# A change to a kernel

A Trainium2 kernel in raw Bass. Each change is traced through the code before it is run; then its result is given, and at the end why.

## The inputs

From the reference program:

~~~python
D_MODEL = 1024
BATCH = 1
SEQ = 512
DEPTH = 1
CONV_WIDTH = 512
CONV_KERNEL = 31
N_HEADS = 8
QK_NOPE_DIM = 64
QK_ROPE_DIM = 32
V_HEAD_DIM = 64
Q_LORA_RANK = 384
KV_LORA_RANK = 256
ROPE_THETA = 10000.0
Q_BLOCK = 128
QK_HEAD_DIM = QK_NOPE_DIM + QK_ROPE_DIM
MLA_WIDTH = N_HEADS * V_HEAD_DIM
D_FF = 2816
FFN_KERNEL = 3
N_BRANCHES = 2
NORM_EPS = 1e-6
IN_SPLITS = (2 * CONV_WIDTH, Q_LORA_RANK, KV_LORA_RANK, QK_ROPE_DIM, N_BRANCHES * D_MODEL)
D_IN = 2 * CONV_WIDTH + Q_LORA_RANK + KV_LORA_RANK + QK_ROPE_DIM + N_BRANCHES * D_MODEL
ATT_HEADS = 8
ATT_HEAD_DIM = 128
KV_LATENT = 256
IDX_HEADS = 8
IDX_DIM = 64
TOPK_MAX = 256
ATT_SCALE = ATT_HEAD_DIM ** -0.5
INDEX_SCALE = (IDX_HEADS ** -0.5) * (IDX_DIM ** -0.5)
DN_HEADS = 8
DN_DK = 128
DN_DV = 128
CONV_WIDTH_2 = 4
CHUNK = 64
N_GROUPS = 4
EXPERTS_PER_GROUP = 8
N_EXPERTS = N_GROUPS * EXPERTS_PER_GROUP
EXPERT_TOPK = 2
EXPERT_FF = 512
MOE_BLOCK = 128
LN_EPS = 1e-5
RMS_EPS = 1e-6
N_IN = sum(COL_SIZES)
def setup_inputs(seed=0):
    out = dict(first_inputs(seed))
    for name, value in second_inputs(seed + 1).items():
        if name != "x":
            out[name + "_2"] = value
    return out
def setup_inputs(seed=0):
    import zlib
    import numpy as np
    out = dict(_drawn_inputs(seed))
    spreads = {}
    factors = {'norm1_g': 4.662,
     'conv_dw_b': 3.056,
     'conv_ln_g': 4.217,
     'conv_ln_b': 4.872,
     'b_conv_out': 3.364,
     'q_norm_g': 8.0,
     'kv_norm_g': 8.0,
     'norm2_g': 3.224,
     'ffn_dw_b': 3.06,
     'b_ada_2': 3.941,
     'kv_norm_g_2': 8.0,
     'dn_norm_g_2': 26.552}
    for name, (base, spread) in spreads.items():
        noise = np.random.default_rng([zlib.crc32(name.encode()), seed]).standard_normal(out[name].shape)
        drawn = base * np.exp(spread * noise) if base else spread * noise
        out[name] = jnp.asarray(drawn.astype(out[name].dtype))
    for name, factor in factors.items():
        out[name] = (out[name] * factor).astype(out[name].dtype)
    return out
~~~

## The kernel

This version passes the check below. Parts that the changes do not touch are left out, as marked.

~~~python
from contextlib import ExitStack
import numpy as np
import concourse.bass as bass
from concourse import mybir
ACT = mybir.ActivationFunctionType
ALU = mybir.AluOpType
AX = mybir.AxisListType
F32 = mybir.dt.float32
I32 = mybir.dt.int32
U32 = mybir.dt.uint32
P = 128
S = 512
TT = S // P
D = 1024
DT = D // P
CW, CK = 512, 31
CT = CW // P
HPAD = CK // 2
H1, NOPE, ROPE, VD = 8, 64, 32, 64
QR, KVR = 384, 256
# ... lines 21 to 25 left out
EPS = 1e-6
# ... lines 27 to 32 left out
        self.emptied = {}
# ... lines 34 to 37 left out
        at = len(self.blocks)
# ... lines 39 to 43 left out
    def job(self, name, i, engine, blocks=None, shared=None):
        n = len(self.jobs)
        self.jobs.append((name, i, engine))
        self.number[name, i] = n
        self.count[engine] += 1
        self.emptied[name, i] = (engine, self.count[engine])
        if blocks is not None:
            at, many = self.weights(blocks), len(blocks)
        elif shared is not None:
            at, many = shared
        else:
            return
        self.first[name, i] = at
        for c in range(at // CHUNK, (at + many - 1) // CHUNK + 1):
            self.last_user[c] = n
def column_blocks(weight, rows, cols):
    return [(weight, k, cols) for k in range(rows // P)]
def span(a, n=P):
    return ("cols", a, n)
# ... lines 63 to 69 left out
def plan_first(p):
    kr = 2 * CW + QR + KVR
    g0 = kr + ROPE
    p.job("ss1", 0, "act")
    for t in range(CT):
        p.job("cgate", t, "act", column_blocks("w_in", D, span(CW + t * P)))
        p.job("cval", t, "dve", column_blocks("w_in", D, span(t * P)))
    for t in range(QR // P):
# ... lines 78 to 85 stand in the diff
        p.job("uq", h, "dve", column_blocks("w_uq", QR, ("rope", base, base + NOPE)))
    for i in range(H1 // 2):
# ... lines 88 to 98 left out
        if i >= 2:
            p.job("pv", i - 2, "dve")
# ... lines 101 to 111 stand in the diff
    p.job("ss2", 0, "act")
    for t in range(FT):
# ... lines 114 to 118 left out
def block_array(inputs, block):
# ... lines 120 to 122 left out
    name, k, cols = block
# ... lines 124 to 142 left out
        for j, at in enumerate((C_WI, C_A, C_B)):
# ... lines 144 to 154 left out
    for i, (w, tiles) in enumerate(((both[:, :D // 2], 4), (both[:, D // 2:], 4), (inputs["w_down_2"][0], 4))):
# ... lines 156 to 166 left out
VECS = {}
def vec_layout():
    at = 0
# ... lines 170 to 175 left out
        VECS[name] = (at, n)
# ... lines 177 to 181 left out
    def put(name, a):
        at, n = VECS[name]
        out[:, at:at + n] = a
# ... lines 185 to 204 left out
class Core:
    def __init__(self, nc, ctx, plan, args):
# ... lines 207 to 209 left out
        self.ps = ctx.enter_context(nc.psum_tensor("banks", [P, BANKS, 512], F32))
        self.ring = self.sb("ring", [P, RING, CHUNK * P])
# ... lines 212 to 218 stand in the diff
        self.route_w = self.sb("route_weights", [P, DT, NG + NE])
        self.route = self.view(RT_, ROUTE)
        rows = nc.dram_tensor("expert_rows", [NB * SLOTS, D], F32, kind="Internal").ap()
# ... lines 222 to 226 left out
    def sb(self, name, shape, dt=F32):
        return self.ctx.enter_context(self.nc.sbuf_tensor(name, shape, dt))
    def sem(self, name):
        if name not in self.sems:
            self.sems[name] = self.ctx.enter_context(self.nc.semaphore(name))
        return self.sems[name]
    def vec(self, name, i=0):
        at = VECS[name][0] + i
        return self.vecs[:, at:at + 1]
    def view(self, at, *shape):
        n = int(np.prod(shape))
        assert at + n <= ARENA, (at, n)
        v = self.arena[:, at:at + n]
        if len(shape) == 2:
            return v.rearrange("p (a b) -> p a b", a=shape[0])
        if len(shape) == 3:
            return v.rearrange("p (a b c) -> p a b c", a=shape[0], b=shape[1])
        return v
    def bank(self, name, i):
        return self.ps[:, self.plan.number[name, i] % BANKS, :]
    def reused(self, name, i):
        return self.plan.number[name, i] >= BANKS
    def bank_free(self, name, i):
        return self.put_away(*self.plan.jobs[self.plan.number[name, i] - BANKS][:2])
    def finished(self, name, i):
        return self.sem("job_done"), self.plan.number[name, i] + 1
    def put_away(self, name, i):
        who, value = self.plan.emptied[name, i]
        return self.sem("emptied_" + who), value
# ... lines 256 to 258 left out
    def weight(self, at, n=1):
        o = at % CHUNK * P
        return self.ring[:, at // CHUNK % RING, o:o + n * P]
    def emptied(self, who, name, i):
        self.given[who] += 1
        assert self.plan.emptied[name, i] == (who, self.given[who]), (name, i, who)
        return self.sem("emptied_" + who)
ARENA = 34936 + 64
X_, H_, BIG_ = 0, 4096, 8192
U_ = BIG_ + FT * S
CV_ = U_ + CT * (S + CK - 1)
C_ = CV_ + CT * S
SQ_ = C_ + 3072
RS_ = SQ_ + 4 * S
TAB_ = RS_ + S
TMP_ = TAB_ + S
O_ = TMP_ + 6 * S
SM_ = O_ + 2048
# ... lines 277 to 279 left out
            sp.wait_ge(c.sem("job_done"), c.plan.last_user[n - RING] + 1)
        sp.dma_start(c.ring[:, n % RING, :], c.args["stream"][n]).then_inc(c.sem(f"weights{n % RING}"), 16)
def first_pe(c, pe):
    x, h = c.view(X_, DT, S), c.view(H_, DT, S)
    qn, kvn = c.view(C_, 3, S), c.view(C_ + 3 * S, 2, S)
    qT, kT, v = c.view(BIG_, H1, S), c.view(BIG_ + 4096, H1, S), c.view(BIG_ + 8192, TT, S)
    sq = c.view(SQ_, 4, S)
    prob, probT = c.view(TMP_, 2, S), c.view(TMP_ + 2 * S, 2, TT, P)
    o, oT = c.view(O_, TT, S), c.view(C_, TT, S)
# ... lines 289 to 312 stand in the diff
    for t in range(CT):
        gemm("cgate", t, lambda k: h[:, k, :], DT)
        gemm("cval", t, lambda k: h[:, k, :], DT)
    for t in range(3):
# ... lines 317 to 328 stand in the diff
    for t in range(TT):
        pe.wait_ge(*c.bank_free("v", t))
        bank = c.bank("v", t)
# ... lines 332 to 335 left out
        m.then_inc(c.sem("job_done"), 1)
# ... lines 337 to 347 left out
                .then_inc(c.sem("job_done"), 1)
# ... lines 349 to 354 left out
            m.then_inc(c.sem("job_done"), 1)
# ... lines 356 to 364 left out
            m.then_inc(c.sem("job_done"), 1)
    for t in range(TT):
        pe.wait_ge(*c.bank_free("ot", t))
        bank = c.bank("ot", t)
# ... lines 369 to 371 left out
        m.then_inc(c.sem("job_done"), 1)
    pe.wait_ge(*c.bank_free("cmean", 0))
    bank = c.bank("cmean", 0)
    pe.wait_ge(c.sem("conv"), CT)
# ... lines 376 to 401 stand in the diff
    qT, kT, v = c.view(BIG_, H1, S), c.view(BIG_ + 4096, H1, S), c.view(BIG_ + 8192, TT, S)
    sq, tmp, rstd = c.view(SQ_, 4, S), c.view(TMP_, 6, S), c.view(RS_, S)
    prob, probT = c.view(TMP_, 2, S), c.view(TMP_ + 2 * S, 2, S)
    o, oT, cv = c.view(O_, TT, S), c.view(C_, TT, S), c.view(CV_, CT, S)
# ... lines 406 to 413 stand in the diff
                a.wait_ge(c.sem("squares_used"), used[0])
            a.activation(sq[:, k % 4, :], source(k), ACT.Square).then_inc(c.sem("squares"), 1)
        used[0] += tiles - 1 - max(tiles - 4, 0)
    def root(name, width, out=None):
        a.wait_ge(*c.finished(name, 0))
        bank = c.bank(name, 0)
        a.activation(rstd if out is None else out, bank, ACT.Sqrt, bias=eps, scale=1.0 / width) \
            .then_inc(c.emptied("act", name, 0), 1)
    a.wait_ge(c.sem("vectors"), 16)
    a.wait_ge(c.sem("constants"), 2)
# ... lines 424 to 429 left out
    for t in range(CT):
        a.wait_ge(*c.finished("cgate", t))
        bank = c.bank("cgate", t)
        if t >= 2:
            a.wait_ge(*c.put_away("cval", t - 2))
        a.activation(tmp[:, t % 2, :], bank, ACT.Sigmoid).then_inc(c.emptied("act", "cgate", t), 1)
    for t in range(3):
        a.wait_ge(*c.finished("qc", t))
        bank = c.bank("qc", t)
# ... lines 439 to 453 stand in the diff
        bank = c.bank("uq", i)
        a.activation(qT[0:NOPE, i, :], bank[0:NOPE], ACT.Copy, scale=(NOPE + ROPE) ** -0.5) \
# ... lines 456 to 458 left out
        bank = c.bank("uk", i)
# ... lines 460 to 463 left out
        bank = c.bank("v", t)
# ... lines 465 to 469 left out
    for i in range(n + 1):
        if i < n:
            a.wait_ge(*c.finished("sc", i))
            bank = c.bank("sc", i)
            a.wait_ge(c.sem("nmax"), i + 1)
            if i >= 2:
                a.wait_ge(*c.finished("pt", i - 2))
            a.activation(prob[:, i % 2, :], bank, ACT.Exp, bias=nmax[:, i % 4:i % 4 + 1],
                         accum_out=rsum[:, i % 4:i % 4 + 1]).then_inc(c.emptied("act", "sc", i), 1)
# ... lines 479 to 487 left out
        bank = c.bank("ot", t)
        a.activation(oT[:, :, t * P:(t + 1) * P], bank.rearrange("p (j q) -> p j q", j=TT), ACT.Copy) \
            .then_inc(c.emptied("act", "ot", t), 1)
    a.wait_ge(*c.finished("cmean", 0))
# ... lines 492 to 515 stand in the diff
        for j, name in enumerate(("fg", "fu")):
# ... lines 517 to 521 left out
            w = VECS["ffn_dw_w"][0] + 3 * f
            a.activation(tmp[:, 2 * (t % 2) + j, :], bank, ACT.Identity, bias=c.vec("ffn_dw_b", f),
# ... lines 524 to 530 stand in the diff
    x, h = c.view(X_, DT, S), c.view(H_, DT, S)
    qc, kvc, kr = c.view(C_, 3, S), c.view(C_ + 3 * S, 2, S), c.view(C_ + 5 * S, S)
    qT = c.view(BIG_, H1, S)
    u, cv = c.view(U_, CT, S + CK - 1), c.view(CV_, CT, S)
    tmp, rstd, tab = c.view(TMP_, 6, S), c.view(RS_, S), c.view(TAB_, S)
# ... lines 536 to 538 left out
    nmax, rsum, rinv = c.view(SM_, 4), c.view(SM_ + 4, 4), c.view(SM_ + 8, 4)
    def rows_times_root(out, source, gain, tiles, name, root):
        for k in range(tiles):
            v.scalar_tensor_tensor(out[:, k, :], source[:, k, :], c.vec(gain, k), root, ALU.mult, ALU.mult) \
                .then_inc(c.sem(name), 1)
    v.wait_ge(c.sem("vectors"), 16)
# ... lines 545 to 571 left out
        bank = c.bank("cval", t)
# ... lines 573 to 590 left out
    def rotate(bank, out, scale):
        v.scalar_tensor_tensor(out[64:96], bank[64:96], scale, tab[64:96], ALU.mult, ALU.mult)
        m = v.scalar_tensor_tensor(tmp[64:96, 5, :], bank[96:P], scale, tab[96:P], ALU.mult, ALU.mult)
        return m
# ... lines 595 to 609 stand in the diff
    rows_times_root(kvc, kvc, "kv_norm_g", 2, "kvn", rstd_kv)
    for i in range(H1):
        v.wait_ge(*c.finished("uq", i))
        bank = c.bank("uq", i)
# ... lines 614 to 625 left out
            v.tensor_reduce(nmax[:, i % 4:i % 4 + 1], bank, AX.X, ALU.max, negate=True).then_inc(c.sem("nmax"), 1)
# ... lines 627 to 658 left out
        bank = c.bank("co", t)
# ... lines 660 to 663 left out
        bank = c.bank("mo", t)
# ... lines 665 to 671 left out
        bank = c.bank("wo", t)
# ... lines 673 to 698 left out
    for t in range(DT):
        v.wait_ge(*c.finished("fd", t))
        bank = c.bank("fd", t)
        v.tensor_tensor(x[:, t, :], x[:, t, :], bank, ALU.add).then_inc(c.emptied("dve", "fd", t), 1)
# ... lines 703 to 708 stand in the diff
    g.wait_ge(c.sem("kr_turned"), 1)
# ... lines 710 to 717 left out
DH = 8
# ... lines 719 to 738 left out
def plan_second(p):
# ... lines 740 to 777 left out
    for t in range(TT):
# ... lines 779 to 800 left out
        for b in (2 * t, 2 * t + 1):
# ... lines 802 to 809 stand in the diff
        p.job("gd", t, "act", column_blocks(w, D, span(C_G + D + t * P)))
# ... lines 811 to 825 left out
QI_, KI_, CK_, MADD_ = B0, B0 + 2048, B0 + 2560, B0 + 3584
QA_, KH_, VH_ = B0 + 5632, B0 + 9728, B0 + 13824
Y_, YT_, PB_ = B0 + 17920, B0 + 19968, B0 + 24064
RS2_ = PB_ + 2048
Q_, K_, V_, BA_ = B0, B0 + 4096, B0 + 8192, B0 + 12288
QE_, ST_, MSK_ = BA_ + 8192, BA_ + 9216, BA_ + 10240
LN_ = Q_
# ... lines 833 to 838 stand in the diff
def sums(c, pe, name, tiles, source, counted, squares, used=True):
    pe.wait_ge(*c.bank_free(name[0], name[1]))
    bank = c.bank(name[0], name[1])
    for k in range(tiles):
        squares[0] += 1
        pe.wait_ge(c.sem(counted), squares[0])
        m = pe.matmul(bank, c.ones[:, :], source(k), start=k == 0, stop=k == tiles - 1)
        m.then_inc(c.sem("job_done") if k == tiles - 1 else c.sem("squares2_used"), 1)
def second_pe(c, pe):
    x, h = c.view(X_, DT, S), c.view(H_, DT, S)
    qi, ki, ck = c.view(QI_, 4, S), c.view(KI_, S), c.view(CK_, 2, S)
    qa, kh, vh = c.view(QA_, HA, S), c.view(KH_, HA, S), c.view(VH_, TT, D)
    y, prob, probT = c.view(Y_, 2, D), c.view(PB_, 2, S), c.view(PB_ + 1024, 2, TT, P)
    sq = c.view(Y_, 4, S)
# ... lines 853 to 870 stand in the diff
        pe.wait_ge(*c.bank_free("sm", t))
        bank = c.bank("sm", t)
        pe.wait_ge(*c.landed(c.plan.first["sm", t]))
# ... lines 874 to 876 left out
        m.then_inc(done, 1)
# ... lines 878 to 882 left out
        t, hd = 1 + i // IH, i % IH
        r = 64 * (hd % 2)
        pe.wait_ge(*c.bank_free("is", i))
        bank = c.bank("is", i)
# ... lines 887 to 897 left out
        bank = c.bank("vh", i)
# ... lines 899 to 904 left out
    for i in range(n + 2):
# ... lines 906 to 921 left out
        if i >= 2:
# ... lines 923 to 932 left out
            if hd == HA - 1:
                for f in range(2):
                    pe.wait_ge(*c.bank_free("y2", 2 * t + f))
# ... lines 936 to 940 left out
                    m.then_inc(done, 1)
# ... lines 942 to 948 stand in the diff
    pe.wait_ge(*c.bank_free("G", 0))
    bank = c.bank("G", 0)
# ... lines 951 to 954 left out
    m.then_inc(done, 1)
    q, k_, v_ = c.view(Q_, DH, S), c.view(K_, DH, S), c.view(V_, DH, S)
    st = c.view(ST_, DH, P)
    def arr(b, i):
        return c.view(BA_ + (b % 2) * 4096 + 512 * i, 4, P)
    def heads(b):
        return range(4 * (b % 2), 4 * (b % 2) + 4)
    def each(name, b, f):
        pe.wait_ge(*c.bank_free(name, b))
        bank = c.bank(name, b)
        for j, hd in enumerate(heads(b)):
            m = f(bank[:, j * P:(j + 1) * P], j, hd)
        m.then_inc(done, 1)
    def mm(out, lhsT, rhs, start=True, stop=True):
        return pe.matmul(out, lhsT, rhs, start=start, stop=stop)
    for t in range(TT):
# ... lines 971 to 983 stand in the diff
            each("la", b, lambda o, j, hd: pe.transpose(o, arr(b, 3)[:, j, :], c.ident[:, :]))
# ... lines 985 to 1003 left out
        for b in pair:
            pe.wait_ge(*c.put_away("w", b))
            if t:
                pe.wait_ge(*c.put_away("st", b - 2))
# ... lines 1008 to 1010 left out
        for b in pair:
# ... lines 1012 to 1031 stand in the diff
        gemm("wo2", t, lambda k: mg[:, k, :], DT)
    pe.wait_ge(*c.bank_free("lmean", 0))
    bank = c.bank("lmean", 0)
# ... lines 1035 to 1037 left out
    m.then_inc(done, 1)
# ... lines 1039 to 1043 left out
        bank = c.bank("rt", t)
# ... lines 1045 to 1052 left out
        bank = c.bank("ht", i)
# ... lines 1054 to 1061 left out
        bank = c.bank("rank", t)
# ... lines 1063 to 1067 left out
    bank = c.bank("total", 0)
# ... lines 1069 to 1074 left out
        bank = c.bank("xt", i)
# ... lines 1076 to 1078 left out
def second_act(c, a):
    x, h = c.view(X_, DT, S), c.view(H_, DT, S)
    qi, ki, ck = c.view(QI_, 4, S), c.view(KI_, S), c.view(CK_, 2, S)
    qa, kh, vh = c.view(QA_, HA, S), c.view(KH_, HA, S), c.view(VH_, TT, D)
    y, yT, prob, probT = c.view(Y_, 2, D), c.view(YT_, DT, S), c.view(PB_, 2, S), c.view(PB_ + 1024, 2, S)
    sq, sqb, relu = c.view(Y_, 4, S), c.view(BA_, 4, S), c.view(PB_, 4, S)
    rstd = c.view(RS2_, S)
    sm = c.small
    sem = c.sem
    def put(name, i, out, func=ACT.Copy, cols=512, **kw):
# ... lines 1089 to 1096 stand in the diff
    for t in range(TT):
        a.wait_ge(*c.finished("sm", t))
        bank = c.bank("sm", t)
        a.activation(tokens(sm, WI_S)[:, t, :], bank[:, 0:8], ACT.Copy, scale=INDEX_SCALE)
        a.activation(tokens(sm, ARAW_S)[:, t, :], bank[:, 8:16], ACT.Copy)
        a.activation(tokens(sm, BETA_S)[:, t, :], bank[:, 16:24], ACT.Sigmoid).then_inc(c.emptied("act", "sm", t), 1)
    for t in range(2):
        a.wait_ge(*c.finished("ck", t))
        bank = c.bank("ck", t)
        a.activation(sq[:, t, :], bank, ACT.Square).then_inc(sem("squares2"), 1)
# ... lines 1107 to 1119 left out
    araw, tmp, tmp2 = sm[:, ARAW_S:ARAW_S + 32], sm[:, TMP_S:TMP_S + 32], sm[:, TMP2_S:TMP2_S + 32]
    a.wait_ge(c.sem("a_abs"), 1)
    a.activation(tmp, tmp, ACT.Exp, scale=-1.0)
    a.drain()
    a.activation(tmp, tmp, ACT.Ln, bias=1.0)
# ... lines 1125 to 1146 left out
    qkv = c.view(Q_, 24, S)
    a.wait_ge(*c.put_away("o2", n - 1))
    for t in range(24):
        a.wait_ge(*c.finished("dc", t))
        bank = c.bank("dc", t)
# ... lines 1152 to 1169 stand in the diff
    a.drain()
    a.activation(sm[:, EG_S:EG_S + 32], sm[:, CUM_S:CUM_S + 32], ACT.Exp)
    a.activation(sm[:, EL_S:EL_S + 32], sm[:, LAST_S:LAST_S + 32], ACT.Exp)
    a.wait_ge(c.sem("g_tail"), 1)
    a.activation(sm[:, ET_S:ET_S + 32], sm[:, ET_S:ET_S + 32], ACT.Exp).then_inc(sem("g_exps"), 1)
    def arr(b, i):
        return c.view(BA_ + (b % 2) * 4096 + 512 * i, S)
    q = c.view(Q_, DH, S)
    for t in range(TT):
# ... lines 1179 to 1190 left out
            put("u", b, arr(b, 3))
        for b in pair:
# ... lines 1193 to 1211 stand in the diff
            a.wait_ge(*c.put_away("ba", t - 2))
        put("ga", t, gate[:, t % 2, :], ACT.Sigmoid)
# ... lines 1214 to 1216 left out
    mean, rs, sql = c.view(LN_ + 2048, S), c.view(LN_ + 2560, S), c.view(LN_, 4, S)
# ... lines 1218 to 1222 left out
        a.activation(sql[:, k % 4, :], x[:, k, :], ACT.Square).then_inc(sem("squares2"), 1)
# ... lines 1224 to 1236 left out
def second_dve(c, v):
    x, h = c.view(X_, DT, S), c.view(H_, DT, S)
    ck, madd = c.view(CK_, 2, S), c.view(MADD_, TT, S)
    y, prob = c.view(Y_, 2, D), c.view(PB_, 2, S)
# ... lines 1241 to 1250 stand in the diff
    v.tensor_tensor(araw, araw, sm[:, DTB_S:DTB_S + 32], ALU.add)
# ... lines 1252 to 1254 left out
    v.tensor_tensor(tmp, tmp, araw, ALU.max).then_inc(sem("a_abs"), 1)
# ... lines 1256 to 1265 left out
        t, hd = 1 + i // IH, i % IH
# ... lines 1267 to 1302 left out
    for i in range(n + 2):
# ... lines 1304 to 1315 left out
        if i >= 2:
# ... lines 1317 to 1325 left out
                v.wait_ge(*c.put_away("y2", 2 * (t - 2) + 1))
# ... lines 1327 to 1341 stand in the diff
        v.wait_ge(c.sem("last_tap"), t + 1)
        w = VECS["conv_w_2"][0] + 4 * t
        for s in (1, 2, 3):
            m = v.scalar_tensor_tensor(qkv[:, t, s:S], bank[:, 0:S - s], c.vecs[:, w + 3 - s:w + 4 - s],
                                       qkv[:, t, s:S], ALU.mult, ALU.add)
# ... lines 1347 to 1359 stand in the diff
    def per_head(table, t, b):
        g0 = 4 * (b % 2)
        return tokens(sm, table)[:, t, g0:g0 + 4].unsqueeze(2).to_broadcast([P, 4, P])
    def wide(bank):
        return bank.rearrange("p (j q) -> p j q", j=4)
    q = c.view(Q_, DH, S)
    st = c.view(ST_, DH, P)
# ... lines 1367 to 1371 left out
    for t in range(TT):
        pair = (2 * t, 2 * t + 1)
        for b in pair:
            g0 = 4 * (b % 2)
            if t:
                v.wait_ge(*c.finished("st", b - 2))
            v.wait_ge(*c.finished("kt", b))
            bank = c.bank("kt", b)
            v.tensor_tensor(arr(b, 0), wide(bank), per_head(KB_S, t, b), ALU.mult)
# ... lines 1381 to 1387 stand in the diff
            v.drain()
            v.tensor_scalar(arr(b, 5), arr(b, 7), 0.0, None, ALU.max)
            v.drain()
            v.tensor_scalar(arr(b, 7), arr(b, 7), 0.0, None, ALU.min).then_inc(sem("decays"), 1)
            v.wait_ge(c.sem("decay_masked"), 2 * b + 1)
# ... lines 1393 to 1400 stand in the diff
            v.tensor_tensor(arr(b, 3), arr(b, 3), c.ident[:, :].unsqueeze(1).to_broadcast([P, 4, P]), ALU.add) \
# ... lines 1402 to 1405 left out
            v.tensor_tensor(arr(b, 4), wide(bank), arr(b, 7), ALU.mult).then_inc(c.emptied("dve", "qk", b), 1)
            v.wait_ge(*c.put_away("gb", b))
            qs = q[:, g0:g0 + 4, t * P:(t + 1) * P]
# ... lines 1409 to 1432 left out
        for b in pair:
            v.wait_ge(*c.finished("st", b))
            bank = c.bank("st", b)
            g0 = 4 * (b % 2)
            for j in range(4):
                el = tokens(sm, EL_S)[:, t, g0 + j:g0 + j + 1]
                m = v.scalar_tensor_tensor(st[:, g0 + j, :], st[:, g0 + j, :], el, bank[:, j * P:(j + 1) * P],
# ... lines 1440 to 1454 stand in the diff
        v.wait_ge(*c.finished("ba", t))
        bank = c.bank("ba", t)
# ... lines 1457 to 1459 left out
        bank = c.bank("bd", t)
# ... lines 1461 to 1467 left out
        bank = c.bank("wo2", t)
        v.scalar_tensor_tensor(x[:, t, :], bank, c.mod[:, 16 + t:17 + t], x[:, t, :], ALU.mult, ALU.add) \
            .then_inc(c.emptied("dve", "wo2", t), 1)
    mean, rs = c.view(LN_ + 2048, S), c.view(LN_ + 2560, S)
# ... lines 1472 to 1483 left out
    for k in range(DT):
        v.tensor_scalar(h[:, k, :], x[:, k, :], c.mod[:, 32 + k:33 + k], c.mod[:, 24 + k:25 + k], ALU.mult, ALU.add) \
# ... lines 1486 to 1491 stand in the diff
    for t in range(1, TT):
# ... lines 1493 to 1538 left out
def modulation(c, v):
# ... lines 1540 to 1542 left out
    for i in range(MOD_TILES):
        v.wait_ge(c.sem(f"ada{i % 4}"), 16 * (i // 4 + 1))
        v.tensor_tensor_reduce(out=product, in0=bufs[:, i % 4, :], in1=row, scale=1.0, scalar=0.0,
                               op0=ALU.mult, op1=ALU.add, accum_out=c.mod[:, i:i + 1]).then_inc(c.sem("ada_used"), 1)
        v.drain()
        yield
    v.wait_ge(c.sem("vectors"), 16)
    at, n = VECS["b_ada_2"]
    v.tensor_tensor(c.mod[:, :], c.mod[:, :], c.vecs[:, at:at + n], ALU.add)
    v.drain()
# ... lines 1553 to 1559 stand in the diff
    a.activation(row, row, ACT.Silu).then_inc(c.sem("condition"), 1)
# ... lines 1561 to 1667 left out
        bank = c.bank("xt", i)
# ... lines 1669 to 1746 left out
def experts_sp(c, sp):
    chunks = len(c.plan.blocks) // CHUNK
    def load(n, part):
        sp.dma_start(expert_place(c, n, part), c.args["experts"][n, part]).then_inc(c.sem(f"expert{part}_{n % 3}"), 16)
    def rows(n):
        for side in range(2):
            sp.dma_start(rows_view(c, n)[side * SLOTS:(side + 1) * SLOTS], slot_rows(c.xs_blocks, n)[side]) \
                .then_inc(c.sem(f"rows{n % 3}"), 16)
    sp.wait_ge(c.sem("y_dn"), DT)
    load(1, 1)
    sp.wait_ge(c.sem("job_done"), c.plan.last_user[chunks - 4] + 1)
    load(0, 0)
    sp.wait_ge(*c.put_away("bd", DT - 1))
    load(1, 2)
    sp.wait_ge(*c.finished("ba", DT - 1))
    load(2, 0)
    for i in range(1, RING):
        sp.wait_ge(c.sem("job_done"), c.plan.last_user[chunks - 4 + i] + 1)
# ... lines 1765 to 1924 left out
        a.activation(z, z, ACT.Identity, bias=fin[:, t:t + 1]).then_inc(c.sem("last_centred"), 1)
# ... lines 1926 to 1957 left out
        v.tensor_tensor(z, z, lnb, ALU.add).then_inc(c.sem("finished"), 1)
# ... lines 1959 to 1970 left out
    for at, name in ((LNG_, "ln_g_row"), (LNB_, "ln_b_row")):
        sp.dma_start(c.view(at, D), c.args[name].to_broadcast([P, D])).then_inc(c.sem("norm_rows"), 16)
    for t in range(TT):
        sp.wait_ge(c.sem("finished"), t + 1)
# ... lines 1975 to 1979 left out
    g.memset(c.ones[:, :], 1.0).then_inc(c.sem("constants"), 1)
    g.drain()
    g.affine_select(out=c.ident[:, :], in_=c.ones[:, :], compare_op=ALU.is_equal, fill=0.0, base=0,
                    pattern=[[-1, P]], channel_multiplier=1).then_inc(c.sem("constants"), 1)
# ... lines 1984 to 2022 left out
            sp.dma_start(c.vecs[:, :], args["vecs"]).then_inc(c.sem("vectors"), 16)
# ... lines 2024 to 2061 left out
~~~

## The check

Each version is built for the chip and then run in the instruction-level simulator with its race detector on. The run must end, and the outputs must be finite and agree with the reference within bounds. A version can fail by a data race, a semaphore race, a deadlock, NaN or inf, wrong values, a read of memory that it has not written, or a refusal by the build. The simulator fills memory that was never written with NaN and refuses most reads of bytes that still belong to an earlier tile.

## Change 1, to the kernel above

~~~diff
--- before.py
+++ after.py
@@ -78,8 +78,8 @@
         p.job("qc", t, "act", column_blocks("w_in", D, span(2 * CW + t * P)))
     for t in range(KVR // P):
         p.job("kvc", t, "act", column_blocks("w_in", D, span(2 * CW + QR + t * P)))
+    p.job("ssq", 0, "act")
     p.job("kr", 0, "dve", column_blocks("w_in", D, ("rope", None, kr)))
-    p.job("ssq", 0, "act")
     p.job("sskv", 0, "act")
     for h in range(H1):
         base = h * (NOPE + ROPE)
@@ -101,11 +101,12 @@
     for t in range(TT):
         p.job("ot", t, "act")
     p.job("cmean", 0, "act")
-    p.job("cvar", 0, "act")
     for t in range(DT):
         p.job("g1", t, "act", column_blocks("w_in", D, span(g0 + t * P)))
+        if t == 0:
+            p.job("cvar", 0, "act")
+        p.job("g2", t, "act", column_blocks("w_in", D, span(g0 + D + t * P)))
         p.job("co", t, "dve", column_blocks("w_conv_out", CW, span(t * P)))
-        p.job("g2", t, "act", column_blocks("w_in", D, span(g0 + D + t * P)))
         p.job("mo", t, "dve", column_blocks("w_mla_out", H1 * VD, span(t * P)))
     for t in range(DT):
         p.job("wo", t, "dve", column_blocks("w_out", D, span(t * P)))
@@ -212,7 +213,7 @@
         self.ident = self.sb("ident", [P, P])
         self.ones = self.sb("ones", [P, P])
         self.vecs = self.sb("vecs", [P, NVEC])
-        self.cons = self.sb("cons", [P, 4])
+        self.cons = self.sb("cons", [P, 4 + DT])
         self.arena = self.sb("arena", [P, ARENA])
         self.small = self.sb("small", [P, SMALL])
         self.mod = self.sb("modulation", [P, MOD_TILES])
@@ -289,24 +290,27 @@
     cv, mg, act = c.view(CV_, CT, S), c.view(BIG_, DT, S), c.view(BIG_, FT, S)
     sq_used = c.sem("squares_used")
     squares = [0, 0]
-    def gemm(name, i, rhs, tiles):
+    def gemm(name, i, rhs, tiles, ready=None):
         if c.reused(name, i):
             pe.wait_ge(*c.bank_free(name, i))
         bank, at = c.bank(name, i), c.plan.first[name, i]
         for k in range(tiles):
             if k == 0 or (at + k) % CHUNK == 0:
                 pe.wait_ge(*c.landed(at + k))
+            if ready:
+                pe.wait_ge(c.sem(ready), k + 1)
             m = pe.matmul(bank, c.weight(at + k), rhs(k), start=k == 0, stop=k == tiles - 1)
         m.then_inc(c.sem("job_done"), 1)
-    def column_sums(name, tiles, counted="squares"):
-        if c.reused(name, 0):
+    def column_sum(name, k, tiles):
+        if k == 0 and c.reused(name, 0):
             pe.wait_ge(*c.bank_free(name, 0))
-        bank = c.bank(name, 0)
+        squares[0] += 1
+        pe.wait_ge(c.sem("squares"), squares[0])
+        m = pe.matmul(c.bank(name, 0), c.ones[:, :], sq[:, k % 4, :], start=k == 0, stop=k == tiles - 1)
+        m.then_inc(c.sem("job_done") if k == tiles - 1 else sq_used, 1)
+    def column_sums(name, tiles):
         for k in range(tiles):
-            squares[0] += 1
-            pe.wait_ge(c.sem(counted), squares[0])
-            m = pe.matmul(bank, c.ones[:, :], sq[:, k % 4, :], start=k == 0, stop=k == tiles - 1)
-            m.then_inc(c.sem("job_done") if k == tiles - 1 else sq_used, 1)
+            column_sum(name, k, tiles)
     pe.wait_ge(c.sem("constants"), 2)
     column_sums("ss1", DT)
     pe.wait_ge(c.sem("h1"), DT)
@@ -317,12 +321,11 @@
         gemm("qc", t, lambda k: h[:, k, :], DT)
     for t in range(2):
         gemm("kvc", t, lambda k: h[:, k, :], DT)
+    column_sums("ssq", 3)
     gemm("kr", 0, lambda k: h[:, k, :], DT)
-    column_sums("ssq", 3)
     column_sums("sskv", 2)
-    pe.wait_ge(c.sem("qn"), 3)
     for i in range(H1):
-        gemm("uq", i, lambda k: qn[:, k, :], 3)
+        gemm("uq", i, lambda k: qn[:, k, :], 3, ready=None if i else "qn")
     pe.wait_ge(c.sem("kvn"), 2)
     for i in range(H1 // 2):
         gemm("uk", i, lambda k: kvn[:, k, :], 2)
@@ -376,26 +379,31 @@
     for k in range(CT):
         m = pe.matmul(bank, c.ones[:, :], cv[:, k, :], start=k == 0, stop=k == CT - 1)
     m.then_inc(c.sem("job_done"), 1)
-    column_sums("cvar", CT)
     for t in range(DT):
         gemm("g1", t, lambda k: h[:, k, :], DT)
-        pe.wait_ge(c.sem("cn"), CT)
-        gemm("co", t, lambda k: cv[:, k, :], CT)
+        if t == 0:
+            column_sums("cvar", CT)
         gemm("g2", t, lambda k: h[:, k, :], DT)
+        gemm("co", t, lambda k: cv[:, k, :], CT, ready=None if t else "cn")
         pe.wait_ge(*c.put_away("ot", TT - 1))
         gemm("mo", t, lambda k: oT[:, k, :], TT)
     pe.wait_ge(*c.put_away("mo", DT - 1))
     for t in range(DT):
         gemm("wo", t, lambda k: mg[:, k, :], DT)
-    column_sums("ss2", DT)
-    pe.wait_ge(c.sem("h2"), DT)
+        if t >= 2:
+            column_sum("ss2", t - 2, DT)
+    for k in (DT - 2, DT - 1):
+        column_sum("ss2", k, DT)
     for t in range(FT):
-        gemm("fg", t, lambda k: h[:, k, :], DT)
+        gemm("fg", t, lambda k: h[:, k, :], DT, ready=None if t else "h2")
         gemm("fu", t, lambda k: h[:, k, :], DT)
     pe.wait_ge(c.sem("act"), FT)
     for t in range(DT):
         gemm("fd", t, lambda k: act[:, k, :], FT)
-    column_sums("ssf", DT)
+        if t >= 2:
+            column_sum("ssf", t - 2, DT)
+    for k in (DT - 2, DT - 1):
+        column_sum("ssf", k, DT)
 def first_act(c, a):
     x, h = c.view(X_, DT, S), c.view(H_, DT, S)
     qc, kvc, kr = c.view(C_, 3, S), c.view(C_ + 3 * S, 2, S), c.view(C_ + 5 * S, S)
@@ -406,8 +414,10 @@
     nmax, rsum = c.view(SM_, 4), c.view(SM_ + 4, 4)
     eps = c.cons[:, 0:1]
     used = [0]
-    def squares(source, tiles, before=lambda k: None):
+    def squares(source, tiles, before=lambda k: None, tables=False):
         for k in range(tiles):
+            if tables and k == tiles - 1:
+                a.activation(nmax[:, 3:4], eps, ACT.Sqrt)
             before(k)
             if k >= 4:
                 used[0] += 1
@@ -439,15 +449,16 @@
         a.activation(sq[:, t, :], bank, ACT.Square).then_inc(c.sem("squares"), 1)
         a.activation(qc[:, t, :], bank, ACT.Copy).then_inc(c.emptied("act", "qc", t), 1)
     used[0] += 2
-    a.wait_ge(*c.finished("ssq", 0))
+    a.wait_ge(c.sem("h1"), DT)
     for t in range(2):
         a.wait_ge(*c.finished("kvc", t))
         bank = c.bank("kvc", t)
-        a.activation(sq[:, t, :], bank, ACT.Square).then_inc(c.sem("squares"), 1)
         a.activation(kvc[:, t, :], bank, ACT.Copy).then_inc(c.emptied("act", "kvc", t), 1)
+    root("ssq", QR)
+    a.drain()
+    for t in range(2):
+        a.activation(sq[:, t, :], kvc[:, t, :], ACT.Square).then_inc(c.sem("squares"), 1)
     used[0] += 1
-    a.wait_ge(c.sem("h1"), DT)
-    root("ssq", QR)
     root("sskv", KVR, c.view(TMP_ + 2 * S, S))
     for i in range(H1):
         a.wait_ge(*c.finished("uq", i))
@@ -492,24 +503,28 @@
     bank = c.bank("cmean", 0)
     a.activation(tmp[:, 4, :], bank, ACT.Copy, scale=1.0 / CW).then_inc(c.emptied("act", "cmean", 0), 1)
     squares(lambda k: cv[:, k, :], CT, lambda k: a.wait_ge(c.sem("centred"), k + 1))
+    a.wait_ge(*c.finished("g1", 0))
+    bank = c.bank("g1", 0)
+    a.activation(tmp[:, 0, :], bank, ACT.Sigmoid).then_inc(c.emptied("act", "g1", 0), 1)
     root("cvar", CW)
     for k in range(CT):
         a.wait_ge(c.sem("scaled"), k + 1)
         a.activation(cv[:, k, :], cv[:, k, :], ACT.Silu, bias=c.vec("conv_ln_b", k), scale=c.vec("conv_ln_g", k)) \
             .then_inc(c.sem("cn"), 1)
     for t in range(DT):
-        a.wait_ge(*c.finished("g1", t))
-        bank = c.bank("g1", t)
-        if t >= 2:
-            a.wait_ge(*c.put_away("co", t - 2))
-        a.activation(tmp[:, t % 2, :], bank, ACT.Sigmoid).then_inc(c.emptied("act", "g1", t), 1)
+        if t:
+            a.wait_ge(*c.finished("g1", t))
+            bank = c.bank("g1", t)
+            if t >= 2:
+                a.wait_ge(*c.put_away("co", t - 2))
+            a.activation(tmp[:, t % 2, :], bank, ACT.Sigmoid).then_inc(c.emptied("act", "g1", t), 1)
         a.wait_ge(*c.finished("g2", t))
         bank = c.bank("g2", t)
         if t >= 2:
             a.wait_ge(*c.put_away("mo", t - 2))
         a.activation(tmp[:, 2 + t % 2, :], bank, ACT.Sigmoid).then_inc(c.emptied("act", "g2", t), 1)
     modulation_act(c, a)
-    squares(lambda k: x[:, k, :], DT, lambda k: a.wait_ge(*c.put_away("wo", k)))
+    squares(lambda k: x[:, k, :], DT, lambda k: a.wait_ge(*c.put_away("wo", k)), True)
     a.wait_ge(c.sem("scaled"), CT)
     root("ss2", D)
     for t in range(FT):
@@ -524,7 +539,7 @@
                          scale=c.vecs[:, w + 1:w + 2]).then_inc(c.sem("middle_tap"), 1)
         a.wait_ge(*c.put_away("fg", t))
         a.activation(tmp[:, 2 * (t % 2), :], tmp[:, 2 * (t % 2), :], ACT.Silu).then_inc(c.sem("gate_silu"), 1)
-    squares(lambda k: x[:, k, :], DT, lambda k: a.wait_ge(*c.put_away("fd", k)))
+    squares(lambda k: x[:, k, :], DT, lambda k: a.wait_ge(*c.put_away("fd", k)), True)
     a.wait_ge(c.sem("h2"), DT)
     root("ssf", D)
 def first_dve(c, v):
@@ -595,15 +610,15 @@
     for _ in range(12):
         next(taps)
     v.wait_ge(c.sem("table"), 1)
+    v.wait_ge(*c.put_away("ssq", 0))
+    v.reciprocal(rstd, rstd)
+    v.drain()
+    rows_times_root(qc, qc, "q_norm_g", 3, "qn", rstd)
     v.wait_ge(*c.finished("kr", 0))
     bank = c.bank("kr", 0)
     rotate(bank, kr, 1.0).then_inc(c.emptied("dve", "kr", 0), 1)
     v.drain()
     v.tensor_tensor(kr[64:96], kr[64:96], tmp[64:96, 5, :], ALU.add).then_inc(c.sem("kr_turned"), 1)
-    v.wait_ge(*c.put_away("ssq", 0))
-    v.reciprocal(rstd, rstd)
-    v.drain()
-    rows_times_root(qc, qc, "q_norm_g", 3, "qn", rstd)
     v.wait_ge(*c.put_away("sskv", 0))
     v.reciprocal(rstd_kv, rstd_kv)
     v.drain()
@@ -703,6 +718,9 @@
     v.wait_ge(*c.put_away("ssf", 0))
     v.reciprocal(rstd, rstd)
     v.drain()
+    for k in range(DT):
+        v.scalar_tensor_tensor(h[:, k, :], x[:, k, :], c.cons[:, 4 + k:5 + k], rstd, ALU.mult, ALU.mult) \
+            .then_inc(c.sem("final_scaled"), 1)
     rows_times_root(x, x, "norm_f_g", DT, "block1", rstd)
 def first_pool(c, g):
     kT, kr = c.view(BIG_ + 4096, H1, S), c.view(C_ + 5 * S, S)
@@ -802,8 +820,9 @@
             p.job("o", b, "act")
             p.job("st", b, "dve")
     for h in range(DH):
-        p.job("sso", h, "act")
         p.job("z", h, "act", column_blocks(w, D, span(C_Z + h * P)))
+    for b in range(2 * TT):
+        p.job("oT", b, "dve")
     for t in range(DT):
         p.job("ga", t, "act", column_blocks(w, D, span(C_G + t * P)))
         p.job("ba", t, "dve", column_blocks("w_br_att_2", D, span(t * P)))
@@ -833,6 +852,7 @@
 (WI_S, ARAW_S, G_S, BETA_S, CUM_S, LAST_S, EG_S, ET_S, EL_S, KB_S, NALOG_S, DTB_S, TMP_S, TMP2_S) = \
     (32 * i for i in range(14))
 M8_S, NM_S, RSUM_S, RINV_S = 448, 472, 476, 480
+SQ_S, SK_S, RK_S, BK_S, BV_S, SO_S = WI_S, ARAW_S, TMP_S, TMP2_S, NALOG_S, DTB_S
 SMALL = 576
 def tokens(small, at):
     return small[:, at:at + 32].rearrange("p (t h) -> p t h", t=TT)
@@ -853,18 +873,19 @@
     sqb = c.view(BA_, 4, S)
     done = c.sem("job_done")
     squares = [0]
-    def gemm(name, i, rhs, tiles):
+    def gemm(name, i, rhs, tiles, ready=None):
         if c.reused(name, i):
             pe.wait_ge(*c.bank_free(name, i))
         bank, at = c.bank(name, i), c.plan.first[name, i]
         for k in range(tiles):
             if k == 0 or (at + k) % CHUNK == 0:
                 pe.wait_ge(*c.landed(at + k))
+            if ready:
+                pe.wait_ge(c.sem(ready), k + 1)
             m = pe.matmul(bank, c.weight(at + k), rhs(k), start=k == 0, stop=k == tiles - 1)
         m.then_inc(c.sem("job_done"), 1)
     pe.wait_ge(c.sem("constants"), 2)
-    pe.wait_ge(c.sem("h"), DT)
-    gemm("ki", 0, lambda k: h[:, k, :], DT)
+    gemm("ki", 0, lambda k: h[:, k, :], DT, ready="h")
     for t in range(4):
         gemm("qi", t, lambda k: h[:, k, :], DT)
     for t in range(TT):
@@ -942,7 +963,14 @@
     for t in range(24):
         gemm("dc", t, lambda k: h[:, k, :], DT)
         if 2 <= t < 18:
-            sums(c, pe, ("l2", t - 2), 1, lambda k: sqb[:, (t - 2) % 4, :], "squares2", squares)
+            pe.wait_ge(*c.bank_free("l2", t - 2))
+            bank = c.bank("l2", t - 2)
+            squares[0] += 1
+            pe.wait_ge(c.sem("squares2"), squares[0])
+            for k in range(TT):
+                m = pe.matmul(bank[:, k:k + 1], sqb[:, (t - 2) % 4, k * P:(k + 1) * P], c.ones[:, 0:1],
+                              start=True, stop=True)
+            m.then_inc(done, 1)
     pe.wait_ge(c.sem("masks"), 1)
     tri = c.view(MSK_, 9, P)[:, 7, :]
     g = tokens(c.small, G_S)
@@ -971,13 +999,12 @@
         ts = slice(t * P, (t + 1) * P)
         pair = (2 * t, 2 * t + 1)
         for b in pair:
-            pe.wait_ge(c.sem("k_norm"), 4 * (b % 2) + 4)
+            pe.wait_ge(c.sem("qkv_silu"), 8 + 4 * (b % 2) + 4)
             each("kt", b, lambda o, j, hd: pe.transpose(o, k_[:, hd, ts], c.ident[:, :]))
-            pe.wait_ge(c.sem("v_silu"), 4 * (b % 2) + 4)
+            pe.wait_ge(c.sem("qkv_silu"), 16 + 4 * (b % 2) + 4)
             each("vt", b, lambda o, j, hd: pe.transpose(o, v_[:, hd, ts], c.ident[:, :]))
             each("gb", b, lambda o, j, hd: mm(o, g[:, t, hd:hd + 1].to_broadcast([P, P]), tri))
             each("kk", b, lambda o, j, hd: mm(o, k_[:, hd, ts], k_[:, hd, ts]))
-            pe.wait_ge(c.sem("q_norm"), 4 * (b % 2) + 4)
             each("qk", b, lambda o, j, hd: mm(o, k_[:, hd, ts], q[:, hd, ts]))
         for b in pair:
             pe.wait_ge(c.sem("unit"), b + 1)
@@ -1012,20 +1039,23 @@
             pe.wait_ge(*c.put_away("ws", b))
             pe.wait_ge(c.sem("q_decayed"), b + 1)
             def out(o, j, hd):
-                mm(o, st[:, hd, :], q[:, hd, ts], stop=False)
-                return mm(o, arr(b, 5)[:, j, :], arr(b, 4)[:, j, :], start=False)
+                mm(o, q[:, hd, ts], st[:, hd, :], stop=False)
+                return mm(o, arr(b, 4)[:, j, :], arr(b, 5)[:, j, :], start=False)
             each("o", b, out)
             each("st", b, lambda o, j, hd: mm(o, arr(b, 1)[:, j, :], arr(b, 5)[:, j, :]))
     for hd in range(DH):
-        sums(c, pe, ("sso", hd), 1, lambda k: sqb[:, hd % 4, :], "squares2", squares)
         gemm("z", hd, lambda k: h[:, k, :], DT)
+    for b in range(2 * TT):
+        ts = slice(b // 2 * P, b // 2 * P + P)
+        pe.wait_ge(c.sem("o_scaled"), b + 1)
+        each("oT", b, lambda o, j, hd: pe.transpose(o, q[:, hd, ts], c.ident[:, :]))
     yT, mg = c.view(K_, DT, S), c.view(V_, DT, S)
     pe.wait_ge(c.sem("y_back"), 16)
     for t in range(DT):
         gemm("ga", t, lambda k: h[:, k, :], DT)
         gemm("ba", t, lambda k: yT[:, k, :], DT)
         gemm("gd", t, lambda k: h[:, k, :], DT)
-        pe.wait_ge(c.sem("y_dn"), DT)
+        pe.wait_ge(*c.put_away("oT", 2 * TT - 1))
         gemm("bd", t, lambda k: q[:, k, :], DT)
     pe.wait_ge(*c.put_away("bd", DT - 1))
     for t in range(DT):
@@ -1089,8 +1119,10 @@
         a.wait_ge(*c.finished(name, i))
         bank = c.bank(name, i)
         a.activation(out, bank[:, 0:cols], func, **kw).then_inc(c.emptied("act", name, i), 1)
-    a.wait_ge(c.sem("vectors"), 16)
-    a.wait_ge(c.sem("constants"), 2)
+    a.wait_ge(c.sem("mod"), 1)
+    for k in range(DT):
+        a.wait_ge(c.sem("final_scaled"), k + 1)
+        a.activation(h[:, k, :], h[:, k, :], ACT.Identity, bias=c.mod[:, k:k + 1]).then_inc(sem("h"), 1)
     put("ki", 0, ki)
     for t in range(4):
         put("qi", t, qi[:, t, :])
@@ -1152,18 +1184,17 @@
         w = VECS["conv_w_2"][0] + 4 * t
         a.activation(qkv[:, t, :], bank, ACT.Copy, scale=c.vecs[:, w + 3:w + 4]).then_inc(sem("last_tap"), 1)
         a.wait_ge(*c.put_away("dc", t))
-        m = a.activation(qkv[:, t, :], qkv[:, t, :], ACT.Silu)
+        a.activation(qkv[:, t, :], qkv[:, t, :], ACT.Silu).then_inc(sem("qkv_silu"), 1)
         if t < 16:
             a.drain()
             if t >= 4:
                 a.wait_ge(*c.finished("l2", t - 4))
             a.activation(sqb[:, t % 4, :], qkv[:, t, :], ACT.Square).then_inc(sem("squares2"), 1)
-        else:
-            m.then_inc(sem("v_silu"), 1)
         if 2 <= t < 18:
-            if t >= 3:
-                a.wait_ge(c.sem("l2_used"), t - 2)
-            put("l2", t - 2, rstd, ACT.Sqrt, bias=c.cons[:, 0:1])
+            put("l2", t - 2, tokens(sm, SQ_S if t < 10 else SK_S)[:, :, (t - 2) % 8], cols=TT)
+        if t == 20:
+            a.wait_ge(c.sem("k_root"), 1)
+            a.activation(sm[:, BV_S:BV_S + 32], sm[:, RK_S:RK_S + 32], ACT.Sqrt).then_inc(sem("k_rooted"), 1)
     a.wait_ge(*c.finished("G", 0))
     bank = c.bank("G", 0)
     a.activation(sm[:, CUM_S:CUM_S + 64], bank[:, 0:64], ACT.Copy).then_inc(c.emptied("act", "G", 0), 1)
@@ -1193,19 +1224,19 @@
             a.wait_ge(*c.finished("o", b))
             bank = c.bank("o", b)
             g0 = 4 * (b % 2)
+            for j in range(4):
+                at = SO_S + 8 * t + g0 + j
+                a.activation(c.view(QE_ + 512 * (b % 2) + j * P, P), bank[:, j * P:(j + 1) * P], ACT.Square,
+                             accum_out=sm[:, at:at + 1])
             a.activation(q[:, g0:g0 + 4, t * P:(t + 1) * P], bank.rearrange("p (j q) -> p j q", j=4), ACT.Copy) \
                 .then_inc(c.emptied("act", "o", b), 1)
-    rs, zt = c.view(BA_ + 2048, 2, S), c.view(BA_ + 3072, 2, S)
+        a.drain()
+    zt = c.view(BA_, DH, S)
     a.wait_ge(*c.put_away("st", 7))
-    a.wait_ge(*c.put_away("o", 7))
+    a.wait_ge(c.sem("o_power"), 1)
+    a.activation(sm[:, SO_S:SO_S + 32], sm[:, SO_S:SO_S + 32], ACT.Sqrt).then_inc(sem("o_root"), 1)
     for hd in range(DH):
-        if hd >= 4:
-            a.wait_ge(*c.finished("sso", hd - 4))
-        a.activation(sqb[:, hd % 4, :], q[:, hd, :], ACT.Square).then_inc(sem("squares2"), 1)
-        if hd >= 2:
-            a.wait_ge(c.sem("y_dn"), hd - 1)
-        put("sso", hd, rs[:, hd % 2, :], ACT.Sqrt, bias=c.cons[:, 0:1], scale=1.0 / P)
-        put("z", hd, zt[:, hd % 2, :], ACT.Silu)
+        put("z", hd, zt[:, hd, :], ACT.Silu)
     gate = c.view(BA_ + 4096, 4, S)
     for t in range(DT):
         if t >= 2:
@@ -1241,10 +1272,6 @@
     relu, score, work = c.view(PB_, 4, S), c.view(YT_, 3, S), c.view(YT_ + 1536, 3, S)
     rstd = c.view(RS2_, S)
     sm, sem = c.small, c.sem
-    v.wait_ge(c.sem("mod"), 1)
-    for k in range(DT):
-        v.tensor_scalar(h[:, k, :], x[:, k, :], c.mod[:, 8 + k:9 + k], c.mod[:, k:k + 1], ALU.mult, ALU.add) \
-            .then_inc(sem("h"), 1)
     v.wait_ge(*c.put_away("sm", TT - 1))
     v.wait_ge(c.sem("decay_params"), 32)
     araw, tmp, tmp2 = sm[:, ARAW_S:ARAW_S + 32], sm[:, TMP_S:TMP_S + 32], sm[:, TMP2_S:TMP2_S + 32]
@@ -1327,15 +1354,6 @@
             v.tensor_scalar(y[:, t % 2, hd * P:(hd + 1) * P], bank[:, 0:AD], rinv, None, ALU.mult) \
                 .then_inc(c.emptied("dve", "o2", j), 1)
     qkv = c.view(Q_, 24, S)
-    def norm(t):
-        v.wait_ge(*c.put_away("l2", t))
-        v.reciprocal(rstd, rstd)
-        v.drain()
-        scale = P ** -0.5 if t < 8 else 1.0
-        v.scalar_tensor_tensor(qkv[:, t, :], qkv[:, t, :], scale, rstd, ALU.mult, ALU.mult) \
-            .then_inc(sem("q_norm" if t < 8 else "k_norm"), 1)
-        v.drain()
-        v.memset(sm[:, TMP2_S:TMP2_S + 1], 0.0).then_inc(sem("l2_used"), 1)
     for t in range(24):
         v.wait_ge(*c.finished("dc", t))
         bank = c.bank("dc", t)
@@ -1347,13 +1365,23 @@
             if s < 3:
                 v.drain()
         m.then_inc(c.emptied("dve", "dc", t), 1)
-        if 2 <= t < 18:
-            norm(t - 2)
+        if t == 19:
+            rk, bk, bv = sm[:, RK_S:RK_S + 32], sm[:, BK_S:BK_S + 32], sm[:, BV_S:BV_S + 32]
+            beta = sm[:, BETA_S:BETA_S + 32]
+            v.wait_ge(*c.put_away("l2", 15))
+            v.tensor_scalar(rk, sm[:, SK_S:SK_S + 32], EPS, None, ALU.add)
+            v.drain()
+            v.reciprocal(rk, rk).then_inc(sem("k_root"), 1)
+            v.drain()
+            v.tensor_tensor(bk, rk, beta, ALU.mult)
+            v.tensor_scalar(sm[:, SQ_S:SQ_S + 32], sm[:, SQ_S:SQ_S + 32], P * EPS, P * EPS * EPS, ALU.mult, ALU.add)
+    v.wait_ge(c.sem("k_rooted"), 1)
+    v.tensor_tensor(bv, bv, beta, ALU.mult)
     v.wait_ge(*c.put_away("G", 0))
     cum, last = sm[:, CUM_S:CUM_S + 32], sm[:, LAST_S:LAST_S + 32]
     v.tensor_tensor(sm[:, ET_S:ET_S + 32], last, cum, ALU.subtract).then_inc(sem("g_tail"), 1)
     v.wait_ge(c.sem("g_exps"), 1)
-    v.tensor_tensor(sm[:, KB_S:KB_S + 32], sm[:, BETA_S:BETA_S + 32], sm[:, EG_S:EG_S + 32], ALU.mult)
+    v.tensor_tensor(sm[:, KB_S:KB_S + 32], bk, sm[:, EG_S:EG_S + 32], ALU.mult)
     v.drain()
     def arr(b, i):
         return c.view(BA_ + (b % 2) * 4096 + 512 * i, 4, P)
@@ -1381,7 +1409,7 @@
             v.tensor_tensor(arr(b, 1), wide(bank), per_head(ET_S, t, b), ALU.mult).then_inc(c.emptied("dve", "kt", b), 1)
             v.wait_ge(*c.finished("vt", b))
             bank = c.bank("vt", b)
-            v.tensor_tensor(arr(b, 2), wide(bank), per_head(BETA_S, t, b), ALU.mult).then_inc(c.emptied("dve", "vt", b), 1)
+            v.tensor_tensor(arr(b, 2), wide(bank), per_head(BV_S, t, b), ALU.mult).then_inc(c.emptied("dve", "vt", b), 1)
             v.wait_ge(*c.finished("gb", b))
             bank = c.bank("gb", b)
             v.tensor_tensor(arr(b, 7), wide(bank), per_head(CUM_S, t, b), ALU.subtract)
@@ -1393,8 +1421,8 @@
             v.wait_ge(*c.finished("kk", b))
             bank = c.bank("kk", b)
             for j in range(4):
-                beta = tokens(sm, BETA_S)[:, t, g0 + j:g0 + j + 1]
-                m = v.scalar_tensor_tensor(arr(b, 3)[:, j, :], bank[:, j * P:(j + 1) * P], beta, arr(b, 5)[:, j, :],
+                beta_k = tokens(sm, BK_S)[:, t, g0 + j:g0 + j + 1]
+                m = v.scalar_tensor_tensor(arr(b, 3)[:, j, :], bank[:, j * P:(j + 1) * P], beta_k, arr(b, 5)[:, j, :],
                                            ALU.mult, ALU.mult)
             m.then_inc(c.emptied("dve", "kk", b), 1)
             v.drain()
@@ -1440,15 +1468,25 @@
                                            ALU.mult, ALU.add)
             m.then_inc(c.emptied("dve", "st", b), 1)
         v.drain()
-    rs, zt = c.view(BA_ + 2048, 2, S), c.view(BA_ + 3072, 2, S)
-    for hd in range(DH):
-        v.wait_ge(*c.put_away("sso", hd))
-        v.reciprocal(rs[:, hd % 2, :], rs[:, hd % 2, :])
-        v.drain()
-        v.scalar_tensor_tensor(q[:, hd, :], q[:, hd, :], c.vec("dn_norm_g_2"), rs[:, hd % 2, :], ALU.mult, ALU.mult)
-        v.drain()
-        v.wait_ge(*c.put_away("z", hd))
-        v.tensor_tensor(q[:, hd, :], q[:, hd, :], zt[:, hd % 2, :], ALU.mult).then_inc(sem("y_dn"), 1)
+    zt = c.view(BA_, DH, S)
+    power = sm[:, SO_S:SO_S + 32]
+    v.wait_ge(*c.put_away("o", 2 * TT - 1))
+    v.scalar_tensor_tensor(power, power, 1.0 / P, sm[:, SQ_S:SQ_S + 32], ALU.mult, ALU.add).then_inc(sem("o_power"), 1)
+    v.wait_ge(c.sem("o_root"), 1)
+    v.reciprocal(power, power)
+    v.drain()
+    for b in range(2 * TT):
+        t, g0 = b // 2, 4 * (b % 2)
+        qs = q[:, g0:g0 + 4, t * P:(t + 1) * P]
+        v.tensor_tensor(qs, qs, per_head(SO_S, t, b), ALU.mult).then_inc(sem("o_scaled"), 1)
+    v.wait_ge(*c.put_away("z", DH - 1))
+    for b in range(2 * TT):
+        t, g0 = b // 2, 4 * (b % 2)
+        v.wait_ge(*c.finished("oT", b))
+        bank = c.bank("oT", b)
+        v.scalar_tensor_tensor(q[:, g0:g0 + 4, t * P:(t + 1) * P], wide(bank), c.vec("dn_norm_g_2"),
+                               zt[:, g0:g0 + 4, t * P:(t + 1) * P], ALU.mult, ALU.mult) \
+            .then_inc(c.emptied("dve", "oT", b), 1)
     gate, mg, tmp = c.view(BA_ + 4096, 4, S), c.view(V_, DT, S), c.view(BA_ + 6144, S)
     for t in range(DT):
         v.wait_ge(*c.put_away("ga", t))
@@ -1486,6 +1524,7 @@
             .then_inc(sem("h3"), 1)
 def second_pool(c, g):
     g.wait_ge(c.sem("h"), DT)
+    g.wait_ge(c.sem("block1"), DT)
     score, madd = c.view(YT_, 3, S), c.view(MADD_, TT, S)
     g.memset(madd[:, 0, 0:P], 0.0)
     g.memset(c.cons[:, 1:2], LN_EPS)
@@ -1553,7 +1592,9 @@
     v.tensor_scalar(c.mod[:, 8:24], c.mod[:, 8:24], 1.0, None, ALU.add)
     v.tensor_scalar(c.mod[:, 32:48], c.mod[:, 32:48], 1.0, None, ALU.add)
     v.drain()
-    v.memset(c.cons[:, 3:4], 0.0).then_inc(c.sem("mod"), 1)
+    at, n = VECS["norm_f_g"]
+    v.tensor_tensor(c.cons[:, 4:4 + DT], c.mod[:, 8:16], c.vecs[:, at:at + n], ALU.mult).then_inc(c.sem("mod"), 1)
+    v.drain()
 def modulation_act(c, a):
     row = c.view(ADA_, D)
     a.wait_ge(c.sem("condition_in"), 16)
~~~

### Trace

1. Hunks in order.
 - plan_first: `ssq` before `kr`; `cvar` after `g1` 0; `g2` before `co`.
 - `cons` grows to 4 + DT columns.
 - first_pe: `gemm` gains `ready`; `column_sum` split out; `ss2` and `ssf` sums interleaved with `wo` and `fd`.
 - first_act: early Sqrt into `nmax[:, 3:4]`; kvc copies before `root("ssq")`, squares after; `g1` 0 sigmoid before `cvar`.
 - first_dve: `qn` before `kr`; h scaled into place under `final_scaled`.
 - plan_second: `sso` gone, `oT` added, after `z`.
 - Small-table aliases `SQ_S` to `SO_S`.
 - second_pe: `ki` waits on `h` per tile; `l2` becomes four one-column matmuls; waits on `qkv_silu`; `out` operands swapped; `oT` transposes; `bd` waits on `oT`.
 - second_act: adds the bias to h; copies `l2`; roots `BV_S` and `SO_S`; eight z tiles at `BA_`.
 - second_dve: `norm` removed; `BK_S`/`BV_S` scaling; final normalisation per token, with `oT`.
 - second_pool: waits on `block1`. modulation: fills `cons[:, 4:12]` and signals `mod`.

2. Early job order. The plan gives qc 0-2, kvc 0-1, ssq, kr, sskv. PE issues kvc, `column_sums("ssq", 3)`, kr, `column_sums("sskv", 2)`, so the order matches. Act empties kvc 0, kvc 1, ssq, sskv, as planned. Could the kvc squares overwrite `sq[:, 0]` before ssq has read it? `root("ssq")` waits on the finished ssq, which closes it; `a.drain()` covers the read of `kvc`. DVE's rstd read follows `put_away("ssq", 0)`.

3. cvar. Plan and PE both go g1 0, cvar, g2 0, co 0, mo 0. Act goes cmean, g1 0, cvar, g2 0, with matching emptied counts. `co` 0 waits `cn` for 1 to 4, so later `co` jobs need no wait. The sigmoid into `tmp[:, 0]` follows finished `ot` jobs, hence the end of the prob reads.

4. Interleaved sums. Does `ss2`, opened after `wo` 2, share a bank with a live wo? Taking eight banks, ss2 is eight numbers after wo 0 and takes its bank; `column_sum` at k = 0 waits `bank_free`, the put-away of wo 0. wo 3 to 7 use other banks. Square k needs wo k and, from k = 4, PE's sum of square k - 4, and PE asks for square t - 2 after wo t: no cycle at t = 2, 5 or 7. The last sum alone increments `job_done`, after wo 7. `ssf` with `fd` is the same.

5. h path. `cons[:, 4+k]` is (1 + scale)·gain, times x·rstd, then Act adds `c.mod[:, k]`: the same value as before. Act waits `final_scaled` k + 1. PE's fg/fu reads of h ended before fd finished. Block1 scaling may still read rstd at `RS_` while Act fills the new block's buffers. The left-out line defines B0; the Pool's score region is held by the added `block1` wait, and Act's first writes, ki and qi, lie at the front of the region. Where the modulation generator is driven is left out, so its completion before the `cons` read is not traced.

6. l2. `sqb` slice [128, 128] against ones [128, 1] yields [tokens, 1] in column k. The Trainium skill says a first matmul clears bits, not data, so four single groups in one bank keep their values. t = 2 writes `SQ_S` head 0, t = 9 head 7, t = 10 `SK_S` head 0, t = 17 head 7. The `sqb` slot waits on finished l2 t - 4. Act's writes over WI and ARAW come after `put_away("o2", n - 1)`, past the indexer.

7. Key scaling. With w = r·u, the recurrence needs β·r² on kk and on decayed keys, and β·r on v. `BK_S` = β·RK and `BV_S` = β·sqrt(RK) supply these. At t = 19 DVE signals `k_root`; Act at t = 20 waits, having already done last_tap 19 and l2 15, so no cycle. `k_rooted` precedes DVE's `bv` product. The factor left off q is made good in the norm: eps·P·(SQ + eps) equals `P * EPS`·SQ + `P * EPS * EPS`.

8. qkv waits. b = 0 needs `qkv_silu` 12 for kt (tiles 8 to 11) and 20 for vt; b = 1 needs 16 and 24. Act gives 24. q tiles 0 to 7 precede 12.

9. Output. `out` gives [tokens, dv]; the squares' scratch at `QE_ + 512 * (b % 2)` stays within 1024 words. Transposes return [dv, tokens], matching gain and zt. z takes eight jobs; oT b waits for z b to be put away. zt occupies `BA_` to `BA_ + 4096`, written after `put_away("st", 7)`; gate starts at +4096. Act waits `o_power`, whose DVE inputs are o 7 and st 7, both earlier. No cycle inside these engines.

10. Waits and signals that lost a partner. Removed signals: `q_norm`, `k_norm`, `l2_used`, `v_silu`, `y_dn`. The shown waits on `q_norm`, `k_norm`, `v_silu` and `l2_used` are removed too. For `y_dn` the diff removes two: PE's `pe.wait_ge(c.sem("y_dn"), DT)` and Act's `a.wait_ge(c.sem("y_dn"), hd - 1)`. Is there a third? In `experts_sp`, which no hunk touches: `sp.wait_ge(c.sem("y_dn"), DT)` followed by `load(1, 1)`.

11. Who increments `y_dn` now? The printed increment was DVE's `v.tensor_tensor(q[:, hd, :], q[:, hd, :], zt[:, hd % 2, :], ALU.mult).then_inc(sem("y_dn"), 1)`, hd = 0 to 7, reaching exactly DT = 8. Its replacement signals `c.emptied("dve", "oT", b)`. `Core.sem` creates a semaphore by name on demand, so the name still builds and its value stays 0. A left-out line adding eight could have let the old PE wait pass before the DVE had normalised q, so none is indicated by the passing code.

12. Consequence. SP stops at 0 >= 8. Behind it on the same engine stand `load(1, 1)`, `load(0, 0)`, `load(1, 2)`, `load(2, 0)` and the output stores gated by `finished`. Expert weights never arrive, so the expert stage cannot finish and the kernel cannot end. The Trainium skill names an unsatisfiable semaphore wait as a usual cause of a hang.

13. Weighing. The reordered jobs, bank reuse, table aliases and algebra close on their printed lines, with the modulation timing untraced. The orphaned `y_dn` wait is met on every schedule. The forecast is a hang on SP.

Verdict before the run: it deadlocks (chance of passing: 4 in 100).

### Result

The version deadlocked.

~~~text
DeadlockException: Deadlock detected!
simulate(): machine quiescent with 23 timeline(s) still parked — deadlock:
  core 0 I-10869: parked on SemWait { wait: SyncWait { sync_type: semaphore, id: 197, ant_name: Some("silu"), wait_mode: sem_ge_imm, wait_value: Some(1), wait_reg: None }, receive_overhead_ns: 7 }
  core 0 I-11513: parked on SemWait { wait: SyncWait { sync_type: semaphore, id: 153, ant_name: Some("output_read"), wait_mode: sem_ge_imm, wait_value: Some(1), wait_reg: None }, receive_overhead_ns: 8 }
  core 0 I-11796: parked on SemWait { wait: SyncWait { sync_type: semaphore, id: 237, ant_name: Some("y_dn"), wait_mode: sem_ge_imm, wait_value: Some(8), wait_reg: None }, receive_overhead_ns: 0 }
  core 0 I-5192: parked on SemWait { wait: SyncWait { sync_type: semaphore, id: 134, ant_name: Some("rows0"), wait_mode: sem_ge_imm, wait_value: Some(32), wait_reg: None }, receive_overhead_ns: 29 }
[cut]
~~~

## Trying a fix

Steps 10 to 12 found it: I-11796 is parked on `y_dn` for 8, the `DT` of the SP wait before `load(1, 1)`. The entry parked on `rows0` for 32 is likely a consumer of the row loads behind it. The message is cut after four entries.

~~~diff
--- before.py
+++ after.py
@@ -1794,5 +1794,5 @@
             sp.dma_start(rows_view(c, n)[side * SLOTS:(side + 1) * SLOTS], slot_rows(c.xs_blocks, n)[side]) \
                 .then_inc(c.sem(f"rows{n % 3}"), 16)
-    sp.wait_ge(c.sem("y_dn"), DT)
+    sp.wait_ge(*c.put_away("oT", 2 * TT - 1))
     load(1, 1)
     sp.wait_ge(c.sem("job_done"), c.plan.last_user[chunks - 4] + 1)
~~~

The last `oT` signal marks the same point as the old eighth `y_dn`: DVE has finished normalising q, has read all of `zt`, and PE and Act are past the delta rule. No work before it needs SP's expert loads, as far as printed. Later `emptied_dve` increments follow the counted ones on DVE. The place of `load(1, 1)` is left out, likely at `BA_`. The main risk is a race or wrong value that the deadlock hid. Chance of passing: 82 in 100.

The patched version passed the check.

The run confirms that the wait on `put_away("oT", 2 * TT - 1)` ends the hang and that no further fault shows in the simulator; the patched version was not run on a chip. The patch cures the fault: SP again waits for a real event, DVE's last read of `zt`, and the change keeps every part. That `load(1, 1)` lands at `BA_` was a guess at a left-out line.

## Why change 1 failed

The rule comes from the code: a wait needs increments that reach its value. Before the change, the old normalisation loop supplied one per head, which also held `load(1, 1)` back until DVE had finished with `q` and `zt`. A chip would hang as well (not run): the Trainium skill on debugging hangs lists unsatisfiable semaphore waits as a cause.

The trace in hindsight. Steps 10 to 12 decided it and hold. Step 5 left the driving of the modulation generator untraced, and step 11 inferred that no left-out line increments `y_dn`; the parked wait shows that its count did not reach 8. The patched version, which differs by one line, passed with the parts that steps 2 to 9 traced left as they were, and the modulation timing too, so the check finds no fault there.

To carry over. When a rewrite deletes the instruction that increments a named semaphore, search every engine's program for waits on that name, including DMA-issuing functions that the change does not touch, and recount what still reaches each wait.
